# A change to a kernel

A Trainium2 kernel in raw Bass. Each change is traced through the code before it is run; then its result is given, and at the end why.

## The inputs

From the reference program:

~~~python
D_MODEL = 1024
BATCH = 1
SEQ = 512
DEPTH = 1
N_META = 16
CHUNK = 64
PAD_FRONT = (-N_META) % CHUNK
CONV_W = 4
RMS_EPS = 1e-6
L2_EPS = 1e-6
LB_FLOOR = 1e-30
A_HEADS = 4
A_DK = 128
A_DV = 128
B_HEADS = 4
B_DK = 128
B_DV = 128
C_HEADS = 4
C_DK = 64
C_DV = 128
C_GK_RANK = 16
C_GK_NORM = 16.0
BRANCH_W = 512
N_BRANCH = 3
N_GROUPS = 4
EXP_PER_GROUP = 8
EXPERT_HIDDEN = 256
TOP_K = 2
IN_SPLITS = (
    A_HEADS * A_DK,
    A_HEADS * A_DK,
    A_HEADS * A_DV,
    A_HEADS * A_DV,
    B_HEADS * (2 * B_DK + B_DV),
    B_HEADS,
    B_HEADS,
    B_HEADS * B_DV,
    C_HEADS * C_DK,
    C_HEADS * C_DK,
    C_HEADS * C_DV,
    C_GK_RANK,
    C_HEADS * C_DV,
    N_BRANCH * D_MODEL,
)
IN_COLS = sum(IN_SPLITS)
kernel_name = "hybrid_hgrn2_gdn_gla_hmoe"
~~~

The reference program's inputs, by name, type and shape:

~~~text
x: float32 [1, 512, 1024]
meta_tokens: float32 [16, 1024]
norm_mix: float32 [1, 1024]
w_in: float32 [1, 1024, 8728]
hgrn_lb_logits: float32 [1, 512]
hgrn_norm: float32 [1, 128]
gdn_conv: float32 [1, 4, 1536]
gdn_a_log: float32 [1, 4]
gdn_dt_bias: float32 [1, 4]
gdn_norm: float32 [1, 128]
gla_gk_w2: float32 [1, 16, 256]
gla_gk_b: float32 [1, 256]
gla_norm: float32 [1, 128]
w_branch: float32 [1, 3, 512, 1024]
w_out: float32 [1, 1024, 1024]
norm_ffn: float32 [1, 1024]
router_group_w: float32 [1, 1024, 4]
router_group_b: float32 [1, 4]
router_expert_w: float32 [1, 1024, 32]
router_expert_b: float32 [1, 32]
expert_w_gate: float32 [1, 4, 8, 1024, 256]
expert_w_up: float32 [1, 4, 8, 1024, 256]
expert_w_down: float32 [1, 4, 8, 256, 1024]
norm_final: float32 [1024]
~~~

## The kernel

This version passes the check below. Parts that the changes do not touch are left out, as marked.

~~~python
import numpy as np
import concourse.bass as bass
from concourse import mybir
from contextlib import ExitStack
F32 = mybir.dt.float32
I32 = mybir.dt.int32
ALU = mybir.AluOpType
ACT = mybir.ActivationFunctionType
AX = mybir.AxisListType
P = 128
D = 1024
KD = D // P
SEQ, META = 512, 16
TOK = META + SEQ
NT = SEQ // P
LEVELS = 7
PADTOK = P + SEQ
NTP = NT + 1
NB, BW = 3, 512
NG, NE, HID = 4, 8, 256
NX = NG * NE
SLOTS = 64
# ... lines 23 to 29 left out
GATES = 5656
R_NORM, R_LB, R_AN, R_BN, R_CN, R_CONV, R_GKB, R_FFN = 0, 8, 12, 13, 14, 15, 63, 65
NROWS = R_FFN + KD
QUARTER = P // 4
# ... lines 34 to 65 left out
    def __init__(self, sem, names, base=0):
        self.sem, self.names, self.at, self.base = sem, names, 0, base
        self.index = {n: k + 1 for k, n in enumerate(names)}
        assert len(self.index) == len(names)
    def after(self, name, i=0):
        return self.sem, i * len(self.names) + (self.base + self.index[name])
# ... lines 72 to 75 left out
    def did(self, name):
        assert self.names[self.at % len(self.names)] == name, (name, self.names[self.at % len(self.names)])
        self.at += 1
        return self.sem, 1
def hybrid_trunk(nc, x, meta_tokens, norm_mix, w_in, hgrn_lb_logits, hgrn_norm, gdn_conv, gdn_a_log,
# ... lines 81 to 84 left out
    with ctx:
        def sb(name, shape, dt=F32):
            return ctx.enter_context(nc.sbuf_tensor(name, shape, dt))
        sems = {}
        def sem(name):
            if name not in sems:
                sems[name] = ctx.enter_context(nc.semaphore(name))
            return sems[name]
        C = sb("C", [P, KCOLS])
        ident, inc, strict = C[:, K_ID:K_ID + P], C[:, K_INC:K_INC + P], C[:, K_STR:K_STR + P]
        reset = C[:, K_RESET:K_RESET + TOK]
        def up(l):
            return C[:, K_UP + l * P:K_UP + (l + 1) * P]
# ... lines 98 to 120 stand in the diff
                self.at, self.end = at, end
            def take(self, n):
                self.at += n
                assert self.at <= self.end, (self.at, self.end)
                return arena[:, self.at - n:self.at]
        ps = ctx.enter_context(nc.psum_tensor("ps", [P, 8 * 512], F32))
        def bank(n, w=512):
            return ps[:, n * 512:n * 512 + w]
# ... lines 129 to 131 left out
        def wide(n):
            return ps[:, n * 1024 + 512 - HALF:n * 1024 + 512 + HALF]
        def real(n):
            return bank(2 * n + 1)
        def over(ap, n):
            return ap.unsqueeze(1).broadcast_to([ap.shape[0], n, ap.shape[1]])
        def tiles(ap, n=NT):
            return ap.rearrange("p (n t) -> p n t", n=n)
# ... lines 140 to 161 left out
        dve0 = Steps(sem("setup_dve"), ["ones", "c1", "c2", "c3", "sqm", "sq0", "dm", "d0", "sq2", "d1", "d2", "rows", "um", "u0", "d3",
                                        "u1", "u2", "u3", "lbm", "lbs", "lb", "om", "lbf", "lnf", "pad", "sm", "smm", "dt",
                                        "sp", "nea", "la0", "bt", "gkm", "g", "gl", "gbrow", "bg", "dk"])
# ... lines 165 to 216 left out
            v.tensor_copy(rowsT[:, :], bank(6, NROWS)).then_inc(*dve0.did("rows"))
# ... lines 218 to 300 left out
        A_R, B_R, C_R, CH = 4, 4, 2, 2
        CK = P // CH
        wv = w_in[0].rearrange("(k p) c -> p k c", p=P)
        A_SEGS = ["f", "q", "g", "v", "t0", "t1"]
        B_SEGS = ["k", "q", "v", "g", "t0", "t1"]
        C_SEGS = ["k", "q", "g0", "g1", "v0", "v1"]
        M_AT = [3, 5]
        blocks = [("a", s, r) for r in range(A_R) for s in A_SEGS]
        for r in range(B_R):
            blocks += [("b", s, r) for s in B_SEGS] + [("c", f"t{2 * (r % 2) + n}", r // 2) for n in range(2)]
        n_first = 0
        for r in range(C_R):
            blocks += [("c", s, r) for s in C_SEGS] + [("m", "ab", n) for n in range(n_first, n_first + M_AT[r])]
# ... lines 314 to 344 stand in the diff
            def __init__(self, name, names):
                self.sem, self.names, self.at = sem(name), names, 0
                self.index = {n: k + 1 for k, n in enumerate(names)}
                assert len(self.index) == len(names)
            def after(self, name):
                return self.sem, self.index[name]
            def did(self, name):
                assert self.names[self.at] == name, (name, self.names[self.at])
                self.at += 1
                return self.sem, 1
# ... lines 355 to 357 left out
        LB = range(1, LEVELS)
# ... lines 359 to 361 left out
        a_act = Order("a_act", [x for r in range(A_R) for x in
                                each(r, ["ab", "e", "l"]) + each(r - 1, ["oo"] if r else []) + each(r, ["ad", "e2", "l2", "k"]) +
                                each(r - 1, ["ln", "ri"] if r else []) +
                                each(r, ["eb", "dec", "abq", "eq", "lq", "eke", "sq", "xa0", "xb0", "abg", "eg", "lg", "xa1", "xb1",
                                         "sg", "keTm", "keTr", "xa2", "xb2", "vc", "xa3", "xb3", "v", "vm", "xa4", "xb4",
                                         "xa5", "xb5", "xa6", "xb6"])] + each(A_R - 1, ["oo", "ln", "ri"]))
        a_dve = Order("a_dve", [x for r in range(A_R) for x in
                                each(r, ["ls", "dif", "mx", "tk", "lf", "b"]) + each(r - 1, ["y1", "y"] if r else []) +
                                each(r, ["dbm", "dbr", "d0", "tq", "q", "qe", "ke", "d1", "za0", "zb0", "tg", "Pd", "d2", "za1", "zb1",
                                         "g", "P0", "d3", "za2", "zb2", "P1", "d4", "za3", "zb3", "P2", "d5", "za4", "zb4", "P3",
                                         "d6", "za5", "zb5", "S0", "S1", "S2", "S3", "P4", "za6", "zb6", "P5", "P6"])] +
                      each(A_R - 1, ["y1", "y"]))
# ... lines 374 to 384 left out
        b_dve = Order("b_dve", [x for r in range(B_R) for x in
                                each(r - 1, ["oq"] if r else []) + each(r, ["k0", "k1", "k2", "k3"]) + (each(r - 1, ["y1", "y"]) if r else each(r, ["pad"])) +
                                each(r, ["tk", "km", "kr", "q0", "q1", "q2", "q3", "dif", "min", "kn", "kb", "Ei", "Es", "tq", "qm", "qr",
                                         "U", "Ua", "Ub", "v0", "v1", "v2", "v3", "gc", "kbg", "kd", "tv", "Da", "vm", "vr", "QK", "Db",
                                         "tg", "vb", "qg", "E1", "D1", "g"] +
                                     [x for l in LB[1:] for x in ((f"E{l}", f"D{l}") if l < LEVELS - 1 else (f"E{l}",))] + chain)] +
# ... lines 391 to 407 left out
        c_dve = Order("c_dve", [x for r in range(C_R) for x in
                                each(r, ["k", "f", "ls", "lf", "b"]) + each(r - 1, c_finish_names() if r else []) +
                                each(r, ["dbm", "dbr", "d0", "q", "qe", "ke"] +
                                     [x for l in LV for x in
                                      (([f"d{l + 1}"] if l + 1 < LEVELS else []) + [f"za{l}", f"zb{l}"] +
# ... lines 413 to 418 stand in the diff
        a_q, a_eb, a_qe = (w.take(SEQ) for _ in range(3))
# ... lines 420 to 464 left out
        HP = P // 2
# ... lines 466 to 477 left out
        def mixers_sync(sp):
            for n, (stage, seg, r) in enumerate(blocks):
# ... lines 480 to 482 left out
                    sp.wait_ge(sem("block_done"), n - RING + 1)
                if stage == "m":
                    src = bv[:, 0:KD, r * P:(r + 1) * P] if seg == "ab" else bv[:, KD + r % 2 * 2:KD + r % 2 * 2 + 2, r // 2 * 512:(r // 2 + 1) * 512]
                else:
                    at = block_columns(stage, seg, r)
                    src = wv[:, :, at:at + P]
                dst = ring[:, n % RING, :, :]
                if (stage, seg) == ("m", "c"):
# ... lines 491 to 530 stand in the diff
                    if r == 0:
                        t.wait_ge(*b_dve.after(f"y.{B_R - 1}"))
                    if r in (0, 1, M_AT[0], M_AT[0] + 1):
                        t.wait_ge(*c_act.after(f"vc_{1 - r % 2}.{int(r >= M_AT[0])}"))
                    else:
                        t.wait_ge(*m_dve.after(f"ab{r - 2}"))
                elif r == 0:
# ... lines 538 to 546 stand in the diff
                if stage == "m":
                    if seg == "ab":
                        b, wt, rhs = (k // 4, r), ring[:, n % RING, k, :], yT[:, k, :]
                        first, last = k % 4 == 0, k % 4 == 3
                    else:
                        b, wt, rhs = (2, r // 2 * 4 + k % 4), ring[:, n % RING, k, :], yT[:, KD + r % 2 * 2 + k // 4, :]
                        first, last = r % 2 == 0 and k < 4, r % 2 == 1 and k >= 4
                    mm = t.matmul(merge_bank[b], wt, rhs, start=first, stop=last)
                    if k == KD - 1:
                        mm.then_inc(sem("block_done"), 1)
                    return
                dst, wt = AT[stage][seg], ring[:, n % RING, k, :]
                if dst.shape[1] == TOK:
                    t.matmul(dst[:, 0:HALF], wt, uT[:, k, 0:HALF], start=(k == 0), stop=(k == KD - 1))
                    mm = t.matmul(dst[:, HALF:], wt, uT[:, k, HALF:], start=(k == 0), stop=(k == KD - 1))
                else:
# ... lines 563 to 571 stand in the diff
            def gram(dst, lhs, rhs):
                for c in range(NT):
                    mm = t.matmul(dst[:, c * P:(c + 1) * P], lhs[:, c * P:(c + 1) * P], rhs[:, c * P:(c + 1) * P], start=True, stop=True)
# ... lines 575 to 605 left out
            def block_products(n, lhs, rhs, l):
                for c in range(first_tile(l), NTP):
                    lo, hi = (slice(c * P + h * HP, c * P + (h + 1) * HP) for h in range(2))
                    at = slice(c * HP, (c + 1) * HP)
                    if 2 << l <= QUARTER:
                        for n4 in range(4):
                            h, q = n4 % 2, n4 // 2
                            rows = slice(h * HP, (h + 1) * HP)
                            first = h * HP + q * QUARTER
# ... lines 615 to 659 left out
            def first_block():
                dst, wt = AT["a"]["f"], ring[:, 0, :, :]
# ... lines 662 to 668 left out
                mm.then_inc(sem("block_done"), 1)
# ... lines 670 to 674 left out
            for r in range(A_R):
# ... lines 676 to 698 left out
                for l in LV:
# ... lines 700 to 718 left out
                    if l == 4:
                        t.wait_ge(*a_act.after(f"vm.{r}"))
                        for c in range(NT):
                            lhs = a_kt[0:META, 0, :] if c == 0 else a_kt[:, c, :]
# ... lines 723 to 729 stand in the diff
                fill(4)
                if r:
                    b_sum(r - 1)
                else:
                    a_sum(A_R - 1)
# ... lines 735 to 772 left out
                for c in range(NTP):
# ... lines 774 to 777 left out
                    mm = t.matmul(vd, b_e[:, cs], b_vb[:, cs], start=True, stop=(c == 0))
# ... lines 779 to 785 stand in the diff
                                 ).then_inc(*b_pe.did(f"S{c}.{r}"))
# ... lines 787 to 801 left out
            def block_grams(z, l, r):
                for c in range(NT):
# ... lines 804 to 813 left out
                    for h in range(1 if l == LEVELS - 1 else 2):
                        for s in range(CH):
                            ks = slice(s * CK, (s + 1) * CK)
                            dst = gram_bank(s)[h * HP:(h + 1) * HP]
# ... lines 818 to 833 left out
                            mm.then_inc(*c_pe.did(f"o_{s}.{r}"))
# ... lines 835 to 841 stand in the diff
                mm.then_inc(*c_pe.did(f"f.{r}"))
                fill(4)
# ... lines 844 to 887 left out
            fill(4)
# ... lines 889 to 906 stand in the diff
            def a_root(r):
                a.wait_ge(*a_pe.after(f"ss.{r}"))
                a.activation(a_ee[0], bank(4), ACT.Ln, bias=eps_c, scale=1.0 / P).then_inc(*a_act.did(f"ln.{r}"))
                a.wait_ge(*a_act.after(f"ln.{r}"))
                a.activation(a_ee[0], a_ee[0], ACT.Exp, scale=-0.5).then_inc(*a_act.did(f"ri.{r}"))
# ... lines 912 to 945 left out
            def token_columns():
# ... lines 947 to 959 left out
                a.activation(q_eg, q_eg, ACT.Ln, bias=one_c).then_inc(*act0.did("bl"))
            for r in range(A_R):
                a.wait_ge(*block_done("a", "f", r))
                softplus(a_act, ("ab", "e", "l"), r, a_tmp, wide(0))
                if r == 0:
                    a.wait_ge(*pe0.after("small"))
# ... lines 966 to 972 stand in the diff
                a.activation(a_k, a_k, ACT.Exp, scale=-1.0, bias=lbc[:, 4 + r:5 + r]).then_inc(*a_act.did(f"k.{r}"))
# ... lines 974 to 976 left out
                a.activation(a_eb, a_b[:, META:], ACT.Exp).then_inc(*a_act.did(f"eb.{r}"))
                a.activation(a_dec, a_b[:, META + P - 1::P], ACT.Exp).then_inc(*a_act.did(f"dec.{r}"))
# ... lines 979 to 992 left out
                a.activation(a_kt[0:META, 0, :], bank(6)[0:META, 0:P], ACT.Copy).then_inc(*a_act.did(f"keTm.{r}"))
                a.activation(a_kt[:, 1:, :], tiles(bank(6))[:, 1:, :], ACT.Copy).then_inc(*a_act.did(f"keTr.{r}"))
                level(a_act, a_dve, a_dd, a_ee, 2, r)
                a.wait_ge(*block_done("a", "v", r))
                a.activation(a_eke, wide(1), ACT.Copy).then_inc(*a_act.did(f"vc.{r}"))
                level(a_act, a_dve, a_dd, a_ee, 3, r)
# ... lines 999 to 1015 stand in the diff
                    a.activation(q_egl, q_gl, ACT.Exp).then_inc(*act0.did("egl"))
                if r == 3:
# ... lines 1018 to 1029 stand in the diff
                if r == 0:
                    a.wait_ge(*a_dve.after(f"y.{A_R - 1}"))
                softplus(b_act, ("abk", "ek", "lk"), r, b_em[:, 0:TOK], b_kbg[:, 0:TOK])
                a.wait_ge(*b_dve.after(f"tk.{r}"))
                a.activation(b_em[:, 0:TOK], b_em[:, 0:TOK], ACT.Exp).then_inc(*b_act.did(f"sk.{r}"))
# ... lines 1035 to 1047 left out
                a.activation(b_nw[:, 0:TOK], b_nw[:, 0:TOK], ACT.Exp).then_inc(*b_act.did(f"sq.{r}"))
                a.wait_ge(*b_dve.after(f"qr.{r}"))
                a.wait_ge(*b_pe.after(f"KK.{r}"))
# ... lines 1051 to 1056 stand in the diff
                a.activation(b_vb[:, 0:TOK], b_vb[:, 0:TOK], ACT.Exp).then_inc(*b_act.did(f"sv.{r}"))
                a.wait_ge(*b_dve.after(f"gc.{r}"))
                softplus(b_act, ("abg", "eg2", "lg"), r, b_nw[:, 0:SEQ], b_g)
                def half_way(l):
                    a.wait_ge(*b_pe.after(f"Z{l}.{r}"))
                    dst, src = (by_half(b_z, l), half_banks(4, l)) if l < LEVELS - 1 else (by_half(b_z, l)[0:HP, 1], half_banks(4, l)[0:HP, 0])
                    a.activation(dst, src, ACT.Copy).then_inc(*b_act.did(f"Z{l}.{r}"))
# ... lines 1064 to 1092 stand in the diff
                    c_roots(r - 1)
                else:
                    b_root(B_R - 1)
                a.wait_ge(*c_dve.after(f"b.{r}"))
                a.activation(c_eb, c_b[:, META:], ACT.Exp).then_inc(*c_act.did(f"eb.{r}"))
# ... lines 1098 to 1133 left out
        def mixers_vector(v):
# ... lines 1135 to 1173 left out
            def b_finish(r):
# ... lines 1175 to 1178 left out
                tt(b_dve, f"y.{r}", yT[:, 4 + r, :], b_es[:, 0:SEQ], b_g)
            def c_finish(r):
                for s in range(CH):
                    v.wait_ge(*c_act.after(f"ri_{s}.{r}"))
                    v.scalar_tensor_tensor(c_zz[s], bank(6 + s), rowsT[:, R_CN:R_CN + 1], c_ee[s], ALU.mult, ALU.mult
# ... lines 1184 to 1197 stand in the diff
                v.wait_ge(*m_dve.after(f"ab{n}"))
                tt(m_dve, f"s{n}", two[:, 0, :], two[:, 0, :], two[:, 1, :], ALU.add)
            def merged_last(n):
                row, sum_ = gates[:, 2 * KD + n, :], gates[:, n, :]
                v.wait_ge(*block_done("m", "c", n // 4 * 2 + 1))
# ... lines 1203 to 1229 left out
            for r in range(A_R):
# ... lines 1231 to 1256 left out
                for l in LV:
# ... lines 1258 to 1271 left out
                            v.tensor_copy(token_rows, bank(7, 2 * P)[0:20]).then_inc(*dve0.did("gbrow"))
                    if l == 1:
# ... lines 1274 to 1292 stand in the diff
                if r == 2:
# ... lines 1294 to 1296 left out
                    v.tensor_tensor(q_kd, q_gl, q_g, ALU.subtract).then_inc(*dve0.did("dk"))
# ... lines 1298 to 1322 left out
            for r in range(B_R):
# ... lines 1324 to 1374 left out
                tt(b_dve, f"Db.{r}", t5(b_d), t5(b_d), over(ident, NTP), ALU.add)
# ... lines 1376 to 1381 stand in the diff
                    if l < LEVELS - 1:
                        v.tensor_copy(next_spare(), one_c)
                        v.copy_predicated(by_half(b_e, l), half_mask(up(l), l), half_banks(6, l)).then_inc(*b_dve.did(f"E{l}.{r}"))
                        v.wait_ge(*b_pe.after(f"ZD{l}.{r}"))
                        v.tensor_copy(next_spare(), one_c)
                        v.copy_predicated(by_half(b_d, l), half_mask(low(l), l), half_banks(4, l)).then_inc(*b_dve.did(f"D{l}.{r}"))
                    else:
                        v.tensor_copy(by_half(b_e, l)[0:HP, 1], half_banks(6, l)[0:HP, 0]).then_inc(*b_dve.did(f"E{l}.{r}"))
# ... lines 1390 to 1397 stand in the diff
                    v.tensor_copy(b_vn[:, cs], bank(4 + c % 2, P)).then_inc(*b_dve.did(f"V{c}.{r}"))
                    if c < NT:
# ... lines 1400 to 1403 left out
                        else:
# ... lines 1405 to 1413 stand in the diff
                v.tensor_copy(c_k, wide(0)).then_inc(*c_dve.did(f"k.{r}"))
                v.wait_ge(*c_pe.after(f"f.{r}"))
                v.tensor_scalar(c_fb, wide(1), rowsT[:, R_GKB + r:R_GKB + r + 1], None, ALU.add).then_inc(*c_dve.did(f"f.{r}"))
                v.wait_ge(*c_act.after(f"l.{r}"))
                v.scalar_tensor_tensor(c_fb, c_fb, 0.0, c_tmp, ALU.min, ALU.subtract).then_inc(*c_dve.did(f"ls.{r}"))
# ... lines 1419 to 1475 left out
        def tail():
# ... lines 1477 to 1516 left out
                sp.wait_ge(sem("block_done"), len(blocks))
# ... lines 1518 to 1650 left out
            def vector(v):
# ... lines 1652 to 1678 left out
                step, tt, ts, red, slots_of = small_steps(v)
                first = NT - 1
# ... lines 1681 to 1686 left out
                def wide(ap, n):
                    return ap.unsqueeze(2).broadcast_to([P, NT, n])
# ... lines 1689 to 1735 left out
            WX, WP, PAIR = 3 * 2 * D, 2 * D, 2 * SLOTS
# ... lines 1737 to 1743 stand in the diff
                       ((masks, spare_rows), gates[:, 12:16, :].rearrange("p a t -> p (a t)"))]
# ... lines 1745 to 1813 left out
            def up_products(t, n, b, toks, gate_used=None, rest_of_rows=None):
                w_up = weights[n][0] if gate_used is None else gate_and_up(n)
                for w in range(2 if isinstance(w_up, tuple) else 1):
                    if w and gate_used:
                        mm.then_inc(gate_used, 1)
                    for k in range(KD):
                        if rest_of_rows and w == 0 and k == KD // 2:
                            t.wait_ge(*rest_of_rows)
                        for half in range(2):
                            dst = bank(2 + b)[half * SLOTS:(half + 1) * SLOTS, 0:2 * P]
# ... lines 1824 to 2274 left out
~~~

## The check

Each version is built for the chip and then run in the instruction-level simulator with its race detector on. The run must end, and the outputs must be finite and agree with the reference within bounds. A version can fail by a data race, a semaphore race, a deadlock, NaN or inf, wrong values, a read of memory that it has not written, or a refusal by the build. The simulator fills memory that was never written with NaN and refuses most reads of bytes that still belong to an earlier tile.

## Change 1, to the kernel above

~~~diff
--- before.py
+++ after.py
@@ -98,23 +98,28 @@
         def low(l):
             return C[:, K_LOW + l * P:K_LOW + (l + 1) * P]
         ones = sb("ones", [P, P])
-        spare = sb("spare", [P, 24])
+        spare = sb("spare", [P, 8])
         spare_at = [0]
         def next_spare():
-            spare_at[0] = (spare_at[0] + 1) % 24
+            spare_at[0] = (spare_at[0] + 1) % 8
             return spare[:, spare_at[0]:spare_at[0] + 1]
         col = sb("col", [P, 16])
         one_c, eps_c, q_eps = col[:, 0:1], col[:, 1:2], col[:, 2:3]
         rowsT = sb("rowsT", [P, NROWS])
         gates = sb("gates", [P, NB * KD, SEQ])
         yT = sb("yT", [P, NB * BW // P, SEQ])
-        ARENA = 29500
+        ARENA = 29684
         arena = sb("arena", [P, ARENA])
         uT = arena[:, 0:KD * TOK].rearrange("p (k t) -> p k t", k=KD)
         o = KD * TOK
-        RING = 10
+        KH, TH = KD // 2, SEQ // 2
+        mixed_u = arena[:, o:o + 4 * KH * TH].rearrange("p (n k t) -> p n k t", n=4, k=KH)
+        o += 4 * KH * TH
+        RING = 6
         ring = arena[:, o:o + RING * KD * P].rearrange("p (s k c) -> p s k c", s=RING, k=KD)
         o += RING * KD * P
+        mixed_w = arena[:, o:o + 3 * KH * P].rearrange("p (n k c) -> p n k c", n=3, k=KH)
+        o += 3 * KH * P
         WORK = o
         class Area:
             def __init__(self, at, end=ARENA):
@@ -314,31 +319,39 @@
             n_first += M_AT[r]
         blocks += [("m", "c", n) for n in range(4)]
         where = {b: n for n, b in enumerate(blocks)}
-        gate_blocks = [b for b in blocks if b[1][0] == "t"]
-        GATE_AT = {"a": (0, 2), "b": (KD, 2), "c": (2 * KD, 4)}
-        def gate_row(stage, n, r):
-            first, each_head = GATE_AT[stage]
-            return first + r * each_head + n
-        def gate_no(stage, n, r):
-            return gate_blocks.index((stage, f"t{n}", r)) + 1
+        gate_pairs = [("a", r) for r in range(A_R)] + [(s, r) for r in range(B_R) for s in "bc"]
+        PAIRS = len(gate_pairs)
+        def pair_no(stage, r):
+            return gate_pairs.index((stage, r))
+        def pair_row(stage, r):
+            return {"a": 0, "b": KD, "c": 2 * KD}[stage] + 2 * r
+        def pair_block(stage, r):
+            return where["c", f"t{2 * (r % 2)}", r // 2] if stage == "c" else where[stage, "t0", r]
         def block_done(stage, seg, r):
             return sem("block_done"), where[stage, seg, r] + 1
-        def gate_read(stage, n, r):
-            return sem("gate_read"), gate_no(stage, n, r)
-        def channel_gates(r, n):
-            return "c", 2 * (r % 2) + n, r // 2
+        R_AT = {"a": 0, "b": 2, "c": 0}
+        N_AT = {"a": 2, "b": 1, "c": 2}
+        def running(stage):
+            return bank(R_AT[stage])[:, 0:TH]
+        def upper_parts(stage):
+            return ps[:, R_AT[stage] * 512 + TH:R_AT[stage] * 512 + 3 * TH]
+        def lower_parts(stage):
+            return bank(N_AT[stage])
+        def gate_rows(stage, r):
+            return gates[:, pair_row(stage, r):pair_row(stage, r) + 2, :]
+        def soft_rows(p):
+            return yT[:, KD + p % 2 * 2:KD + p % 2 * 2 + 2, :]
         def block_columns(stage, seg, r):
             if seg[0] == "t":
-                return GATES + gate_row(stage, int(seg[1:]), r) * P
+                return GATES + ({"a": 2 * r, "b": KD + 2 * r, "c": 2 * KD + 4 * r}[stage] + int(seg[1:])) * P
             first, step = {"a": {"f": (A_F, P), "q": (A_Q, P), "g": (A_G, P), "v": (A_I, P)},
                            "b": {"k": (B_QKV + BW, P), "q": (B_QKV, P), "v": (B_QKV + 2 * BW, P), "g": (B_G, P)},
                            "c": {"k": (C_K, P), "q": (C_Q, P), "g0": (C_G, 2 * P), "g1": (C_G + P, 2 * P),
                                  "v0": (C_V, 2 * P), "v1": (C_V + P, 2 * P)}}[stage][seg]
             return first + r * step
-        AT = {"a": {"f": wide(0), "q": real(1), "g": real(0), "v": wide(1), "t0": real(0), "t1": real(1)},
-              "b": {"k": wide(0), "q": wide(1), "v": wide(0), "g": real(1), "t0": bank(2), "t1": real(1)},
-              "c": {"k": wide(0), "q": real(0), "g0": real(1), "g1": real(0), "v0": wide(1), "v1": wide(0),
-                    "t0": real(0), "t1": real(1), "t2": real(0), "t3": real(1)}}
+        AT = {"a": {"f": wide(0), "q": real(1), "g": real(0), "v": wide(1)},
+              "b": {"k": wide(0), "q": wide(1), "v": wide(0), "g": real(1)},
+              "c": {"k": wide(0), "q": real(0), "g0": real(1), "g1": real(0), "v0": wide(1), "v1": wide(0)}}
         merge_bank = {(b, n): bank(2 * (n % 2) + b) for b in range(2) for n in range(KD)}
         merge_bank.update({(2, n): bank(n) for n in range(KD)})
         class Order:
@@ -413,6 +426,12 @@
                                        (both([f"P{l - 1}"]) if l else both(["Pd"])) +
                                        {0: ["gc_0"], 1: ["gc_1"], 2: ["tg_0"], 3: ["tg_1", "g_0"], 4: ["g_1"], 5: ["S0", "S1", "S2", "S3"]}.get(l, []))] + both([f"P{LEVELS - 1}"]))] +
                       each(C_R - 1, c_finish_names()))
+        pair_pool = Order("pair_weights", [f"{n}.{p}" for p in range(PAIRS) for n in ("S1", "S2", "S4", "S3")])
+        pair_pe = Order("pair_products", [f"{n}.{p}" for p in range(PAIRS) for n in ("P1", "P5", "P6", "P3")])
+        pair_copy = Order("pair_copies", [f"{n}.{p}" for p in range(PAIRS) for n in ("P1",)])
+        pair_sum = Order("pair_sums", [f"{n}.{p}" for p in range(PAIRS) for n in ("U2", "U3", "upper", "corner", "lower")])
+        pair_soft = Order("pair_soft", [f"{n}.{p}" for p in range(PAIRS) for n in ("size", "small", "soft")])
+        tokens_mixed = Order("tokens_mixed", ["T1", "T2", "T3", "T4"])
         m_dve = Order("merge_dve", [x for n in range(KD) for x in (f"ab{n}", f"s{n}")] + [x for n in range(KD) for x in (f"c{n}", f"h{n}")])
         w = Area(WORK)
         a_fb, a_k, a_b, a_lf, a_tmp, a_eke = (w.take(TOK) for _ in range(6))
@@ -491,40 +510,87 @@
                     dst = dst.rearrange("p k c -> p (k c)").rearrange("p (k c) -> p k c", k=2)
                 sp.dma_start(dst, src).then_inc(sem(f"block_loaded{n % RING}"), 16)
         def mixers_gpsimd(g):
+            def mix_tokens():
+                u = [[uT[:, i * KH:(i + 1) * KH, META + l * TH:META + (l + 1) * TH] for l in range(2)] for i in range(2)]
+                t1, t2, t3, t4 = (mixed_u[:, n] for n in range(4))
+                g.wait_ge(*dve0.after(f"u{NT - 1}"))
+                g.tensor_tensor(t1, u[0][1], u[0][0], ALU.subtract).then_inc(*tokens_mixed.did("T1"))
+                g.wait_ge(*tokens_mixed.after("T1"))
+                g.tensor_tensor(t2, u[1][1], t1, ALU.subtract).then_inc(*tokens_mixed.did("T2"))
+                g.tensor_tensor(t3, u[1][1], u[0][1], ALU.subtract).then_inc(*tokens_mixed.did("T3"))
+                g.wait_ge(*tokens_mixed.after("T2"))
+                g.tensor_tensor(t4, u[1][0], t2, ALU.subtract).then_inc(*tokens_mixed.did("T4"))
+            def mix_weights(stage, r):
+                n, p = pair_block(stage, r), pair_no(stage, r)
+                first, second = ring[:, n % RING, :, :], ring[:, (n + 1) % RING, :, :]
+                s1, s2, s4 = (mixed_w[:, m] for m in range(3))
+                for m in (n, n + 1):
+                    g.wait_ge(sem(f"block_loaded{m % RING}"), (m // RING + 1) * 16)
+                if p:
+                    g.wait_ge(*pair_pe.after(f"P5.{p - 1}"))
+                g.tensor_tensor(s1, second[:, 0:KH], second[:, KH:], ALU.add).then_inc(*pair_pool.did(f"S1.{p}"))
+                g.wait_ge(*pair_pool.after(f"S1.{p}"))
+                if p:
+                    g.wait_ge(*pair_pe.after(f"P6.{p - 1}"))
+                g.tensor_tensor(s2, s1, first[:, 0:KH], ALU.subtract).then_inc(*pair_pool.did(f"S2.{p}"))
+                g.wait_ge(*pair_pool.after(f"S2.{p}"))
+                if p:
+                    g.wait_ge(*pair_pe.after(f"P3.{p - 1}"))
+                g.tensor_tensor(s4, first[:, KH:], s2, ALU.subtract).then_inc(*pair_pool.did(f"S4.{p}"))
+                g.tensor_tensor(second[:, 0:KH], first[:, 0:KH], second[:, 0:KH], ALU.subtract).then_inc(*pair_pool.did(f"S3.{p}"))
+            mix_tokens()
+            for r in range(A_R - 1):
+                mix_weights("a", r)
             g.wait_ge(*dve0.after("gbrow"))
             g.dma_start(rows_dram, token_rows).then_inc(sem("rows_sent"), 16)
             g.wait_ge(sem("rows_sent"), 16)
+            mix_weights("a", A_R - 1)
             rv = rows_dram.rearrange("(t h) (k p) -> k h t p", h=B_R, k=2)
             for r in range(B_R):
                 g.wait_ge(*(b_pe.after(f"o.{r - 1}") if r else a_dve.after(f"y.{A_R - 1}")))
                 g.dma_start(t5(b_gr), rv[0, r].unsqueeze(0).broadcast_to([P, NTP, P])).then_inc(sem("decay_rows"), 16)
                 g.dma_start(t5(b_br), rv[1, r].unsqueeze(0).broadcast_to([P, NTP, P])).then_inc(sem("beta_rows"), 16)
+                mix_weights("b", r)
+                mix_weights("c", r)
         def mixers_tensor(t):
-            left = [(n, k) for n in range(len(blocks)) for k in range(KD)]
+            first_of_pair = {pair_block(*q): q for q in gate_pairs}
+            left = []
+            for n, (_, seg, _) in enumerate(blocks):
+                if seg[0] != "t":
+                    left += [(n, k) for k in range(KD)]
+                elif n in first_of_pair:
+                    left += [(n, k) for k in range(14)]
+            def pair_upper_free(p):
+                t.wait_ge(*pair_sum.after(f"upper.{p}"))
             def wait_for_bank(stage, seg, r):
                 if stage == "a":
                     if seg == "f":
-                        t.wait_ge(*(gate_read("a", 0, r - 1) if r else dve0.after(f"u{NT - 1}")))
+                        if r:
+                            pair_upper_free(pair_no("a", r - 1))
+                        else:
+                            t.wait_ge(*dve0.after(f"u{NT - 1}"))
                     elif seg == "q":
-                        t.wait_ge(*(gate_read("a", 1, r - 1) if r else dve0.after(f"u{NT - 1}")))
+                        t.wait_ge(*(a_act.after(f"vc.{r - 1}") if r else dve0.after(f"u{NT - 1}")))
+                    elif seg == "g":
+                        t.wait_ge(*a_dve.after(f"tk.{r}"))
                     else:
-                        t.wait_ge(*{"g": a_dve.after(f"tk.{r}"), "v": a_dve.after(f"q.{r}"), "t0": a_dve.after(f"g.{r}"),
-                                    "t1": a_act.after(f"vc.{r}")}[seg])
+                        t.wait_ge(*a_dve.after(f"q.{r}"))
+                        if r:
+                            t.wait_ge(*pair_sum.after(f"lower.{pair_no('a', r - 1)}"))
                 elif stage == "b":
-                    if seg in "kq":
-                        n = "kq".index(seg)
-                        t.wait_ge(*(gate_read(*channel_gates(r - 1, n)) if r else gate_read("a", n, A_R - 1)))
+                    last = pair_no("c", r - 1) if r else pair_no("a", A_R - 1)
+                    if seg == "k":
+                        pair_upper_free(last)
+                    elif seg == "q":
+                        t.wait_ge(*pair_sum.after(f"lower.{last}"))
                     else:
-                        t.wait_ge(*b_dve.after(f"{ {'v': 'k3', 'g': 'q3', 't0': 'q3', 't1': 'gc'}[seg]}.{r}"))
+                        t.wait_ge(*b_dve.after(f"{ {'v': 'k3', 'g': 'q3'}[seg]}.{r}"))
                 elif stage == "c":
-                    if seg[0] == "t":
-                        head, n = 2 * r + int(seg[1]) // 2, int(seg[1]) % 2
-                        t.wait_ge(*(gate_read("b", 1, head) if n else b_dve.after(f"v3.{head}")))
-                    elif seg == "k":
+                    if seg == "k":
                         if r:
                             t.wait_ge(*m_dve.after(f"ab{2 * ((M_AT[0] - 1) // 2)}"))
                         else:
-                            t.wait_ge(*gate_read(*channel_gates(B_R - 1, 0)))
+                            pair_upper_free(pair_no("c", B_R - 1))
                     else:
                         t.wait_ge(*c_dve.after({"q": "k", "g0": "f", "g1": "q", "v0": "gc_0", "v1": "gc_1"}[seg] + f".{r}"))
                 elif seg == "ab":
@@ -538,9 +604,57 @@
                     t.wait_ge(*m_dve.after(f"ab{KD - 1}"))
                 else:
                     t.wait_ge(*c_dve.after(f"y_{CH - 1}.{C_R - 1}"))
+            def pair_step(n, step):
+                stage, r = first_of_pair[n]
+                p = pair_no(stage, r)
+                first, second = ring[:, n % RING, :, :], ring[:, (n + 1) % RING, :, :]
+                early, late = (uT[:, :, META + l * TH:META + (l + 1) * TH] for l in range(2))
+                name = ("P2", "P1", "P5", "P6", "P3", "P7", "P4")[step // 2]
+                if step % 2 == 0:
+                    if name == "P2":
+                        t.wait_ge(sem(f"block_loaded{n % RING}"), (n // RING + 1) * 16)
+                    if name == "P5":
+                        if p == 0:
+                            t.wait_ge(*tokens_mixed.after("T4"))
+                        t.wait_ge(*pair_pool.after(f"S1.{p}"))
+                        if stage == "c":
+                            pair_upper_free(p - 1)
+                        else:
+                            t.wait_ge(*{"a": a_act.after(f"vc.{r}"), "b": b_dve.after(f"v3.{r}")}[stage])
+                    if name == "P6":
+                        t.wait_ge(*pair_pool.after(f"S2.{p}"))
+                        t.wait_ge(*pair_copy.after(f"P1.{p}"))
+                    if name == "P3":
+                        t.wait_ge(*pair_pool.after(f"S4.{p}"))
+                        if stage == "c":
+                            t.wait_ge(*pair_sum.after(f"lower.{p - 1}"))
+                        else:
+                            t.wait_ge(*{"a": a_dve.after(f"g.{r}"), "b": b_dve.after(f"gc.{r}")}[stage])
+                    if name == "P7":
+                        t.wait_ge(*pair_pool.after(f"S3.{p}"))
+                        t.wait_ge(*pair_sum.after(f"U2.{p}"))
+                    if name == "P4":
+                        t.wait_ge(sem(f"block_loaded{(n + 1) % RING}"), ((n + 1) // RING + 1) * 16)
+                wt, rhs, dst = {"P1": (first[:, 0:KH], early[:, 0:KH], running(stage)),
+                                "P2": (first[:, KH:], early[:, KH:], upper_parts(stage)[:, 0:TH]),
+                                "P3": (mixed_w[:, 2], late[:, KH:], upper_parts(stage)[:, TH:]),
+                                "P4": (second[:, KH:], mixed_u[:, 3], lower_parts(stage)[:, 0:TH]),
+                                "P5": (mixed_w[:, 0], mixed_u[:, 0], lower_parts(stage)[:, TH:]),
+                                "P6": (mixed_w[:, 1], mixed_u[:, 1], running(stage)),
+                                "P7": (second[:, 0:KH], mixed_u[:, 2], running(stage))}[name]
+                for k in range(step % 2 * 2, step % 2 * 2 + 2):
+                    mm = t.matmul(dst, wt[:, k, :], rhs[:, k, :], start=(k == 0), stop=(k == KH - 1))
+                if step % 2:
+                    if name in ("P7", "P4"):
+                        mm.then_inc(sem("block_done"), 1)
+                    elif name != "P2":
+                        mm.then_inc(*pair_pe.did(f"{name}.{p}"))
             def block_step():
                 n, k = left.pop(0)
                 stage, seg, r = blocks[n]
+                if n in first_of_pair:
+                    pair_step(n, k)
+                    return
                 if k == 0:
                     t.wait_ge(sem(f"block_loaded{n % RING}"), (n // RING + 1) * 16)
                     wait_for_bank(stage, seg, r)
@@ -563,9 +677,10 @@
                     mm = t.matmul(dst, wt, uT[:, k, META:], start=(k == 0), stop=(k == KD - 1))
                 if k == KD - 1:
                     mm.then_inc(sem("block_done"), 1)
-            def fill(steps):
-                for _ in range(min(steps, len(left))):
-                    block_step()
+            def fill(steps, last=len(blocks)):
+                for _ in range(steps):
+                    if left and left[0][0] <= last:
+                        block_step()
             def through(stage, seg, r):
                 while left and left[0][0] <= where[stage, seg, r]:
                     block_step()
@@ -723,7 +838,7 @@
                             rhs = a_vm if c == 0 else a_vt[:, (c - 1) * P:c * P]
                             mm = t.matmul(bank(7)[:, c * P:(c + 1) * P], lhs, rhs, start=True, stop=True)
                         mm.then_inc(*a_pe.did(f"kv.{r}"))
-                    fill(3)
+                    fill(3 if l < 5 else 2)
                 through(*(("a", "f", r + 1) if r + 1 < A_R else ("b", "k", 0)))
             a_out(A_R - 1)
             for r in range(B_R):
@@ -779,7 +894,7 @@
                     if c:
                         mm = t.matmul(vd, b_nw[:, cs], b_s[:, (c - 1) * P:c * P], start=False, stop=True)
                     mm.then_inc(*b_pe.did(f"V{c}.{r}"))
-                    fill(2)
+                    fill(2, where["b", "q", r + 1] if r + 1 < B_R else where["c", "k", 0])
                     t.wait_ge(*b_dve.after(f"V{c}.{r}"))
                     if c < NT:
                         t.matmul(bank(7)[:, c % 2 * P:(c % 2 + 1) * P], b_kd[:, cs], b_vn[:, cs], start=True, stop=True
@@ -835,7 +950,7 @@
             for r in range(C_R):
                 if r:
                     c_out(r - 1)
-                t.wait_ge(*(m_dve.after(f"ab{2 * (M_AT[0] // 2) - 1}") if r else gate_read(*channel_gates(B_R - 1, 1))))
+                t.wait_ge(*(m_dve.after(f"ab{2 * (M_AT[0] // 2) - 1}") if r else pair_sum.after(f"lower.{pair_no('c', B_R - 1)}")))
                 t.wait_ge(sem("small_loaded"), 96)
                 for lo in (0, HALF):
                     mm = t.matmul(wide(1)[:, lo:lo + HALF], gkw2[:, r * P:(r + 1) * P], gkT[:, lo:lo + HALF], start=True, stop=True)
@@ -889,18 +1004,27 @@
             c_sum(C_R - 1)
             fill(len(left))
         def mixers_scalar(a):
-            def gate_begin(stage, n, r):
-                g, row = gate_no(stage, n, r), gates[:, gate_row(stage, n, r), :]
-                a.wait_ge(*block_done(stage, f"t{n}", r))
-                a.activation(row, AT[stage][f"t{n}"], ACT.Abs).then_inc(sem("gate_size"), 1)
-                a.wait_ge(sem("gate_size"), g)
-                a.activation(row, row, ACT.Exp, scale=-1.0).then_inc(sem("gate_small"), 1)
-                a.wait_ge(sem("gate_small"), g)
-                a.activation(row, row, ACT.Ln, bias=one_c).then_inc(sem("gate_soft"), 1)
-            def gate_end(stage, n, r):
-                row = gates[:, gate_row(stage, n, r), :]
-                a.wait_ge(*gate_read(stage, n, r))
-                a.activation(row, row, ACT.Exp).then_inc(sem("gate_made"), 1)
+            def keep_product(stage, r):
+                p = pair_no(stage, r)
+                a.wait_ge(*pair_pe.after(f"P1.{p}"))
+                a.activation(gates[:, pair_row(stage, r), 0:TH], running(stage), ACT.Copy).then_inc(*pair_copy.did(f"P1.{p}"))
+            def gate_size(stage, r):
+                p = pair_no(stage, r)
+                a.wait_ge(*pair_sum.after(f"lower.{p}"))
+                if p >= 2:
+                    a.wait_ge(sem("gate_read"), p - 1)
+                a.activation(soft_rows(p), gate_rows(stage, r), ACT.Abs).then_inc(*pair_soft.did(f"size.{p}"))
+            def gate_small(stage, r):
+                p = pair_no(stage, r)
+                a.wait_ge(*pair_soft.after(f"size.{p}"))
+                a.activation(soft_rows(p), soft_rows(p), ACT.Exp, scale=-1.0).then_inc(*pair_soft.did(f"small.{p}"))
+            def gate_soft(stage, r):
+                p = pair_no(stage, r)
+                a.wait_ge(*pair_soft.after(f"small.{p}"))
+                a.activation(soft_rows(p), soft_rows(p), ACT.Ln, bias=one_c).then_inc(*pair_soft.did(f"soft.{p}"))
+            def gate_end(stage, r):
+                a.wait_ge(sem("gate_read"), pair_no(stage, r) + 1)
+                a.activation(gate_rows(stage, r), gate_rows(stage, r), ACT.Exp).then_inc(sem("gate_made"), 1)
             def a_square(r):
                 a.wait_ge(*a_pe.after(f"o.{r}"))
                 a.activation(a_dd[0], bank(6), ACT.Square).then_inc(*a_act.did(f"oo.{r}"))
@@ -966,7 +1090,7 @@
                     a.activation(gkT[:, :], wide(2), ACT.Copy).then_inc(*act0.did("gk"))
                 if r:
                     a_square(r - 1)
-                    gate_end("a", 1, r - 1)
+                    gate_end("a", r - 1)
                 a.wait_ge(*a_dve.after(f"dif.{r}"))
                 softplus(a_act, ("ad", "e2", "l2"), r, a_eke, a_lf)
                 a.wait_ge(*a_dve.after(f"tk.{r}"))
@@ -999,17 +1123,18 @@
                 a.wait_ge(*a_pe.after(f"vT.{r}"))
                 a.activation(a_vt, bank(7), ACT.Copy).then_inc(*a_act.did(f"v.{r}"))
                 a.activation(a_vm, bank(6, P)[0:META], ACT.Copy).then_inc(*a_act.did(f"vm.{r}"))
+                keep_product("a", r)
                 level(a_act, a_dve, a_dd, a_ee, 4, r)
                 level(a_act, a_dve, a_dd, a_ee, 5, r)
                 if r == 0:
                     token_columns()
-                gate_begin("a", 0, r)
                 level(a_act, a_dve, a_dd, a_ee, 6, r)
-                gate_end("a", 0, r)
                 if r == 0:
                     a.wait_ge(*dve0.after("bt"))
                     a.activation(q_eg, q_eg, ACT.Exp).then_inc(*act0.did("sgm"))
-                gate_begin("a", 1, r)
+                gate_size("a", r)
+                gate_small("a", r)
+                gate_soft("a", r)
                 if r == 1:
                     a.wait_ge(*dve0.after("gl"))
                     a.activation(q_eg, q_g, ACT.Exp).then_inc(*act0.did("eg"))
@@ -1018,12 +1143,12 @@
                     a.wait_ge(*dve0.after("dk"))
                     a.activation(q_kd, q_kd, ACT.Exp).then_inc(*act0.did("ekd"))
             a_square(A_R - 1)
-            gate_end("a", 1, A_R - 1)
+            gate_end("a", A_R - 1)
             for r in range(B_R):
                 if r:
                     b_square(r - 1)
                     b_root(r - 1)
-                    gate_end(*channel_gates(r - 1, 0))
+                    gate_end("c", r - 1)
                 else:
                     a_root(A_R - 1)
                 a.wait_ge(*b_dve.after(f"k3.{r}"))
@@ -1051,6 +1176,7 @@
                 a.activation(b_kb[:, 0:SEQ], b_qf[:, P:], ACT.Square, scale=Q_SCALE).then_inc(*b_act.did(f"qq.{r}"))
                 a.wait_ge(*b_pe.after(f"N.{r}"))
                 a.activation(b_n, pair(4), ACT.Copy).then_inc(*b_act.did(f"N.{r}"))
+                keep_product("b", r)
                 a.wait_ge(*b_dve.after(f"v3.{r}"))
                 softplus(b_act, ("abv", "ev", "lv"), r, b_vb[:, 0:TOK], b_s[:, 0:TOK])
                 a.wait_ge(*b_dve.after(f"tv.{r}"))
@@ -1064,29 +1190,27 @@
                 half_way(1)
                 a.wait_ge(*b_dve.after(f"tg.{r}"))
                 a.activation(b_nw[:, 0:SEQ], b_nw[:, 0:SEQ], ACT.Exp).then_inc(*b_act.did(f"sg.{r}"))
-                for l in LB[1:]:
-                    half_way(l)
-                    if l == 2:
-                        gate_begin("b", 0, r)
-                        if r:
-                            gate_end(*channel_gates(r - 1, 1))
-                    if l == 3:
-                        gate_end("b", 0, r)
-                    if l == 4:
-                        gate_begin("b", 1, r)
-                    if l == 5:
-                        gate_end("b", 1, r)
+                half_way(2)
+                half_way(3)
+                half_way(4)
+                keep_product("c", r)
+                gate_size("b", r)
+                half_way(5)
+                gate_small("b", r)
+                half_way(6)
+                gate_soft("b", r)
                 a.wait_ge(*b_pe.after(f"nw.{r}"))
                 a.activation(b_nw, pair(4), ACT.Copy, scale=-1.0).then_inc(*b_act.did(f"nw.{r}"))
-                gate_begin(*channel_gates(r, 0))
-                gate_begin(*channel_gates(r, 1))
+                gate_size("c", r)
+                gate_small("c", r)
+                gate_soft("c", r)
+                gate_end("b", r)
             for r in range(C_R):
                 if r:
                     c_square(r - 1)
                 else:
                     b_square(B_R - 1)
-                    for n in range(2):
-                        gate_end(*channel_gates(B_R - 1, n))
+                    gate_end("c", B_R - 1)
                 a.wait_ge(*c_dve.after(f"f.{r}"))
                 softplus(c_act, ("ab", "e", "l"), r, c_tmp, c_fb)
                 if r:
@@ -1184,14 +1308,34 @@
                                            ).then_inc(*c_dve.did(f"y1_{s}.{r}"))
                     v.wait_ge(*c_dve.after(f"y1_{s}.{r}"))
                     tt(c_dve, f"y_{s}.{r}", yT[:, 8 + 2 * r + s, :], c_zz[s], c_g[s])
-            def gate_part(stage, n, r):
-                row = gates[:, gate_row(stage, n, r), :]
-                v.wait_ge(sem("gate_soft"), gate_no(stage, n, r))
-                v.scalar_tensor_tensor(row, AT[stage][f"t{n}"], 0.0, row, ALU.min, ALU.subtract).then_inc(sem("gate_read"), 1)
+            def gate_second(stage, r):
+                p, row = pair_no(stage, r), gates[:, pair_row(stage, r), :]
+                v.wait_ge(*pair_pe.after(f"P6.{p}"))
+                v.wait_ge(*pair_copy.after(f"P1.{p}"))
+                v.tensor_tensor(row[:, TH:], running(stage), row[:, 0:TH], ALU.add).then_inc(*pair_sum.did(f"U2.{p}"))
+            def gate_upper(stage, r):
+                p, n = pair_no(stage, r), pair_row(stage, r)
+                row, below = gates[:, n, :], gates[:, n + 1, :]
+                v.wait_ge(sem("block_done"), pair_block(stage, r) + 1)
+                v.wait_ge(*pair_sum.after(f"U2.{p}"))
+                v.tensor_tensor(below[:, TH:], running(stage), row[:, TH:], ALU.add).then_inc(*pair_sum.did(f"U3.{p}"))
+                v.wait_ge(*pair_sum.after(f"U3.{p}"))
+                v.tensor_tensor(row, upper_parts(stage), row, ALU.add).then_inc(*pair_sum.did(f"upper.{p}"))
+                v.wait_ge(*pair_sum.after(f"upper.{p}"))
+                v.tensor_tensor(row[:, TH:], lower_parts(stage)[:, TH:], row[:, TH:], ALU.add).then_inc(*pair_sum.did(f"corner.{p}"))
+            def gate_lower(stage, r):
+                p, row = pair_no(stage, r), gates[:, pair_row(stage, r) + 1, :]
+                v.wait_ge(sem("block_done"), pair_block(stage, r) + 2)
+                v.wait_ge(*pair_sum.after(f"U3.{p}"))
+                v.tensor_tensor(tiles(row, 2), tiles(lower_parts(stage), 2), over(row[:, TH:], 2), ALU.add).then_inc(*pair_sum.did(f"lower.{p}"))
+            def gate_part(stage, r):
+                p, rows = pair_no(stage, r), gate_rows(stage, r)
+                v.wait_ge(*pair_soft.after(f"soft.{p}"))
+                v.scalar_tensor_tensor(rows, rows, 0.0, soft_rows(p), ALU.min, ALU.subtract).then_inc(sem("gate_read"), 1)
             def merged(n):
                 two = gates[:, n:2 * KD:KD, :]
                 if n == 0:
-                    v.wait_ge(sem("gate_made"), NB * KD)
+                    v.wait_ge(sem("gate_made"), PAIRS)
                 v.wait_ge(*block_done("m", "ab", n))
                 v.tensor_tensor(two, ps[:, 2 * (n % 2) * 512:2 * (n % 2) * 512 + 1024].rearrange("p (b t) -> p b t", b=2), two, ALU.mult
                                 ).then_inc(*m_dve.did(f"ab{n}"))
@@ -1274,19 +1418,21 @@
                         v.wait_ge(*a_act.after(f"sg.{r}"))
                         tt(a_dve, f"g.{r}", a_g, real(0), a_sg)
                     if l == 5:
+                        gate_second("a", r)
                         states(a_dve, a_pe, a_st, a_dec, r)
                     if l:
                         v.wait_ge(*a_pe.after(f"gr{l - 1}.{r}"))
                         v.wait_ge(*a_dve.after(f"P{l - 2}.{r}" if l > 1 else f"Pd.{r}"))
                         pick(a_dve, f"P{l - 1}.{r}", a_pm, l - 1, gram_bank(l))
                     if l == LEVELS - 1:
+                        gate_upper("a", r)
                         if r == 0:
                             decays_and_strengths()
-                        gate_part("a", 0, r)
                 v.wait_ge(*a_pe.after(f"gr{LEVELS - 1}.{r}"))
                 v.wait_ge(*a_dve.after(f"P{LEVELS - 2}.{r}"))
                 pick(a_dve, f"P{LEVELS - 1}.{r}", a_pm, LEVELS - 1, gram_bank(LEVELS))
-                gate_part("a", 1, r)
+                gate_lower("a", r)
+                gate_part("a", r)
                 if r == 0:
                     v.wait_ge(*act0.after("sgm"))
                     v.tensor_tensor(q_beta, q_eg, valid[:, :], ALU.mult).then_inc(*dve0.did("gkm"))
@@ -1376,6 +1522,7 @@
                 less("g", b_nw[:, 0:SEQ], b_g, b_nw[:, 0:SEQ], r)
                 v.wait_ge(*b_pe.after(f"vT.{r}"))
                 tt(b_dve, f"vb.{r}", t5(b_vb), t5(pair(6)), head_col(q_beta, r))
+                gate_second("b", r)
                 tt(b_dve, f"qg.{r}", b_qg, b_qf[:, P:], b_eg)
                 for l in LB:
                     v.wait_ge(*b_pe.after(f"EZ{l}.{r}"))
@@ -1390,8 +1537,14 @@
                     if l == 1:
                         v.wait_ge(*b_act.after(f"sg.{r}"))
                         tt(b_dve, f"g.{r}", b_g, b_g, b_nw[:, 0:SEQ])
-                    if l in (2, 4):
-                        gate_part("b", l // 2 - 1, r)
+                    if l == 2:
+                        gate_upper("b", r)
+                    if l == 3:
+                        gate_lower("b", r)
+                    if l == 5:
+                        gate_second("c", r)
+                    if l == LEVELS - 1:
+                        gate_upper("c", r)
                 for c in range(NTP):
                     cs = slice(c * P, (c + 1) * P)
                     v.wait_ge(*b_pe.after(f"V{c}.{r}"))
@@ -1405,9 +1558,11 @@
                             v.wait_ge(*b_dve.after(f"S{c - 1}.{r}"))
                             v.scalar_tensor_tensor(b_s[:, cs], b_s[:, (c - 1) * P:c * P], q_egl[:, c * 4 + r:c * 4 + r + 1], src,
                                                    ALU.mult, ALU.add).then_inc(*b_dve.did(f"S{c}.{r}"))
+                    if c == 0:
+                        gate_lower("c", r)
                     if c == 1:
-                        gate_part(*channel_gates(r, 0))
-                gate_part(*channel_gates(r, 1))
+                        gate_part("b", r)
+                gate_part("c", r)
             b_add_squares(B_R - 1)
             for r in range(C_R):
                 v.wait_ge(*block_done("c", "k", r))
@@ -1737,7 +1892,7 @@
             U, YR, LATE, BY_HALF = 6, len(yr), 2, 2
             def in_one(at):
                 return (arena[:, at:at + 2 * WP].rearrange("p (w x) -> p w x", w=2), arena[:, at + 2 * WP:at + WX])
-            apart = arena[:, 2 * WX + 828:ARENA].rearrange("p (w x) -> p w x", w=2)[:, :, 0:WP]
+            apart = (arena[:, 2 * WX + 828:2 * WX + 828 + WP], arena[:, ARENA - KD * D:ARENA - KD * D + WP])
             masks, spare_rows = C[:, K_UP:K_UP + WP], gates[:, 18:22, :].rearrange("p a t -> p (a t)")
             weights = [in_one(ARENA - KD * D - WX), in_one(0), in_one(WX), in_one(ARENA - WX),
                        (apart, yT[:, 8:12, :].rearrange("p a t -> p (a t)")),
~~~

### Trace

1. Hunks in order.
- Layout: `spare` 24 to 8; ARENA 29500 to 29684; `mixed_u`, RING 6 and `mixed_w` placed before WORK.
- Tables: gate pairs replace gate blocks; `running`, `upper_parts`, `lower_parts`, `soft_rows` defined; gate entries leave `AT`.
- Orders: `pair_weights`, `pair_products`, `pair_copies`, `pair_sums`, `pair_soft`, `tokens_mixed`.
- GpSimd: `mix_tokens`, `mix_weights`, around the row DMAs.
- TensorE: 14 steps per pair, new bank waits, `fill` with a limit, smaller fills at l 5 and 6.
- ScalarE: `keep_product`, and size/small/soft/end per pair.
- VectorE: `gate_second`, `gate_upper`, `gate_lower`, `gate_part`.
- Tail: `apart` becomes two slices.

2. Layout in floats. KD*TOK = 4224; mixed_u 4*4*256 = 4096 gives 8320; ring 6*1024 gives 14464; mixed_w 3*512 = 1536 gives WORK = 16000. The work area was 29500-14464 = 15036 and is now 13684. Does every `Area` still fit? Many takes are left out, so the sum cannot be formed. SBUF as a whole grows by 184-16 = 168 floats, 672 bytes.

3. Algebra. Let A11, A12 be the halves of `first`, A21, A22 those of `second`, and B_il the quarters of uT.
- Pool makes S1 = A21+A22, S2 = S1-A11, S4 = A12-S2, S3 = A11-A21.
- Tokens: T1 = B12-B11, T2 = B22-T1, T3 = B22-B12, and t4 = B21-T2, the negative of Winograd's T4.
- Products: P1 = A11·B11, P2 = A12·B21, P3 = S4·B22, P4 = A22·t4, P5 = S1·T1, P6 = S2·T2, P7 = S3·T3.
- U2 = P1+P6 and U3 = U2+P7. The upper row is [P1+P2, U2+P3], and `corner` adds P5 to its right half. The lower row is U3 + [P4, P5]; with t4 negated the plus sign is right. All four quarters match.

4. In-place sums. U2 goes to `row[:, TH:]` while P1 stays in `row[:, 0:TH]`. `upper` waits U3, which reads U2. `lower` writes both halves of a row while reading its right half: the left half is written first, and then each right element is read before being overwritten. One input is PSUM and one SBUF, so two-port splitting is impossible. This closes.

5. Written bits. P2 fills bank R columns 256:512 and finishes before P1 starts in columns 0:256. P6 and P7 reuse `running` with start at k=0. P5 ends before P4 starts in bank N. The Trainium skill's PSUM page says a start clears bits over the bank and not data; no group is open when another starts there. `upper_parts` spans banks R and R+1, but P2 and P3 each stay in one bank.

6. Reuse of `running`. P6 waits `pair_copy.after(P1.p)`; P7 waits U2. For stage a the banks are 0, 1 and N=2. Bank 0 was read by `tk`, which block g waited on; P5 waits `vc` for bank 2; P3 waits `g` for bank 1. For b, R=2 and N=1: g waited q3, P5 waits v3, P3 waits gc. For c, P2 writes bank 0 after b's P5 had waited v3, P5 waits upper of b for bank 2, and P3 waits lower of b for bank 1. The next f/k waits upper, and v/q waits lower. a's q takes bank 3 behind `vc`. All covered.

7. Question: is `corner` separated from P4? `gate_upper` waits only `block_done` at pair_block+1, set by P7. `corner` reads bank N columns 256:512, while P4 writes columns 0:256 of that bank with no wait on `corner`. The bytes are disjoint, but the skill's PSUM page counts any same-bank, same-quadrant overlap as a collision. In stage a, vector reaches it after gr5; fills of 2 at l 5 and 6 may place P4 later than gr5. In stage b, EZ2/ZD2 may already follow P4. The fill counts before these are left out, so overlap is not proven. U3 (256 columns) and `upper` (512) run before `corner`, which gives P4 time. This stays open as the main doubt.

8. Pool hazards. S2 waits S1; S4 waits S2; S3 overwrites `second[:, 0:KH]` after S1's read is awaited. Each mixed_w slot waits P5, P6 or P3 of p-1. T2 waits T1 and T4 waits T2. `tokens_mixed.after("T4")` needs all four increments, so T3 is covered. Operands are all SBUF, legal on GpSimd.

9. Ring. P7 gives `block_done` for slot n: the last readers of `first` are S4 and S3, and P7 waited S3. P4 frees n+1. For r=0, blocks 4 and 5 sit in slots 4 and 5 with no wait; block 11 needs block_done >= 6, which pair 0 supplies. No cycle.

10. Pool order in stage b. `mix_weights("b", r)` follows `b_pe.after(o.{r-1})`. Could TensorE meet P5 of b r before o.{r-1}? The new `fill(2, where["b", "q", r + 1])` stops at q, and for the last r at ("c","k",0). That closes the printed route; the other fills are unseen.

11. Orders. Each pair yields U2, U3, upper, corner, lower; stage b calls second b, upper b (l=2), lower b (l=3), second c (l=5), upper c (l=6), lower c (c=0): list order. Soft runs b fully before c. `gate_lower("c")` at c=0 needs P4 of c issued before TensorE waits on V1; the hidden fills decide that.

12. `soft_rows(p)` alternates yT rows 8:10 and 10:12. Size of p waits gate_read >= p-1, so part p-2 has finished reading. c_finish writes those rows only after all parts on VectorE. `gate_made`: 4+4+4 ends = PAIRS = 12.

13. Tail. WX = 6144, WP = 2048. `apart` is 13116:15164 and 21492:23540; weights[0] is 15348:21492 and weights[3] starts at 23540. No overlap. `up_products` already takes tuples. `spare` with 8 columns spans four levels, separated by b_pe waits that follow E and D.

14. Weighing. Algebra, in-place sums, ring, gate buffers and semaphore orders hold as printed. The riskiest new access is `corner` against P4 in bank N: different bytes, no direct wait. Unseen space and fill counts are the other doubts. For the rest, `upper.{p}`, `lower.{p}` and `pair_copy.after(f"P1.{p}")` close the bank reuse. The forecast is a pass, with a bank conflict as the chief alternative.

Verdict before the run: it passes the check (chance of passing: 64 in 100).

### Result

The version failed with a data race.

~~~text
PsumBankConflict: PSUM bank conflict (core 0): DVE READ(ps) and the earlier PE WRITE(ps) both use PSUM bank 2, partitions 0-31, and nothing orders them: the earlier instruction is PE instruction #279 and engine DVE is only synchronized with PE instructions through #271.
Prior Instruction I-4156 :  PE Matmult out=[dt.float32@ps_set+1024:[[4096, 128], [1, 256]]] in=[dt.float32@arena_set+8064:[[29684, 128], [1, 256]], dt.float32@arena_set+14336:[[29684, 128], [1, 128]]] start_tensor_calc=False stop_tensor_calc=True tile_size=(128, 128) tile_position=(0, 0)  update:S[block_done]++1
Current Instruction I-1837 : DVE TensorTensor wait:S[pair_sums]>=3 out=[dt.float32@gates_set+256:[[12288, 128], [1, 256]]] in=[dt.float32@ps_set+1280:[[4096, 128], [1, 256]], dt.float32@gates_set+256:[[12288, 128], [1, 256]]] op=AluOpType.add  update:S[pair_sums]++1
~~~

## Trying a fix

Step 7 of the trace found this: the DVE read at ps+1280 is `corner` of pair 0, waiting only for `upper` (`pair_sums` 3), while PE #279, writing ps+1024, ends P4. Both use bank 2. `corner` must follow P4's `block_done`, which `gate_lower` already awaits.

~~~diff
--- before.py
+++ after.py
@@ -1322,10 +1322,10 @@
                 v.wait_ge(*pair_sum.after(f"U3.{p}"))
                 v.tensor_tensor(row, upper_parts(stage), row, ALU.add).then_inc(*pair_sum.did(f"upper.{p}"))
-                v.wait_ge(*pair_sum.after(f"upper.{p}"))
-                v.tensor_tensor(row[:, TH:], lower_parts(stage)[:, TH:], row[:, TH:], ALU.add).then_inc(*pair_sum.did(f"corner.{p}"))
             def gate_lower(stage, r):
                 p, row = pair_no(stage, r), gates[:, pair_row(stage, r) + 1, :]
+                above = gates[:, pair_row(stage, r), :]
                 v.wait_ge(sem("block_done"), pair_block(stage, r) + 2)
-                v.wait_ge(*pair_sum.after(f"U3.{p}"))
+                v.wait_ge(*pair_sum.after(f"upper.{p}"))
+                v.tensor_tensor(above[:, TH:], lower_parts(stage)[:, TH:], above[:, TH:], ALU.add).then_inc(*pair_sum.did(f"corner.{p}"))
                 v.tensor_tensor(tiles(row, 2), tiles(lower_parts(stage), 2), over(row[:, TH:], 2), ALU.add).then_inc(*pair_sum.did(f"lower.{p}"))
             def gate_part(stage, r):
~~~

All three stages now read bank N only after P4. The order U2, U3, upper, corner, lower is kept; waiting for `upper` also covers U3. Later writers of bank N wait for `lower`, whose count includes `corner`, and `gate_size` waits for it too. No wait on TensorE is added earlier than before, so no new deadlock is expected. The remaining risk is a second fault in the unseen work areas or fill counts, previously hidden by this one. Chance of passing: 77 in 100.

The patched version passed the check.

The pass confirms that placing `corner` behind P4's `block_done` removes the reported conflict, and the check found no second fault behind it. The patch cures the fault with a real order; the patched version was not run on a chip. It gives up only the chance for `corner` to run before P4, which would have been legal only if P4 had waited for it. `lower` already had that wait, and no other printed place needs mending.

## Why change 1 failed

The deciding rule is in the Trainium skill's PSUM page: conflict goes by bank and 32-partition quadrant, not by bytes. That page measured TensorE writes against VectorE reads at disjoint columns of a bank raising `PSUM_COLLISION`, mostly with wrong read data. A chip would be harmed whenever the two overlap in time; whether they do here was not run.

Before the change each gate block filled one bank alone, and `gate_part` read it behind `gate_soft`, whose chain starts at that block's `block_done`.

The trace in hindsight. Step 7 found the exact pair and the missing wait, then weakened it: "U3 (256 columns) and `upper` (512) run before `corner`, which gives P4 time." Elapsed time orders nothing between engines. It also left the pair open because "overlap is not proven", although the question was whether a wait orders it. Step 14 then forecast a pass over that open doubt.

The printed code pointed the other way: `gate_upper` and `gate_lower` read the same bank N, but only the second waited for the last product into it. Any cover would likely have been a gram wait. The printed hunk cuts the fill to 2 at levels 5 and 6, and step 7 itself said that P4 may fall after gr5.

Step 5 checked the bank only for written bits between TensorE groups, which says nothing about a VectorE reader. The layout sums of steps 2 and 13 recount correctly.

To carry over. When one PSUM bank collects two products and a reader takes one half early, check the read against every matmul into that bank and quadrant, not only the one whose columns it reads: either the reader waits for the matmul, or the matmul waits for the reader. Accesses by two different engines to one bank and quadrant that nothing orders are a fault however much work stands between.
